# A change to a kernel

A Trainium2 kernel in Tile. Each change is traced through the code before it is run; then its result is given, and at the end why.

## The inputs

From the reference program:

~~~python
D_MODEL = 1024
BATCH = 1
SEQ = 256
DEPTH = 2
D_FF = 2816
DSA_HEADS = 4
DSA_HEAD_DIM = 128
IDX_HEADS = 8
IDX_DIM = 64
TOPK_MAX = 256
RWKV_HEADS = 8
RWKV_HEAD_DIM = 64
RWKV_WIDTH = RWKV_HEADS * RWKV_HEAD_DIM
DECAY_LORA = 64
AAA_LORA = 64
GATE_LORA = 128
RWKV_GN_EPS = 64e-5
DIFF_HEADS = 4
DIFF_QK_DIM = 64
DIFF_V_DIM = 2 * DIFF_QK_DIM
N_BRANCH = 3
BRANCH_WIDTH = 512
Q_BLOCK = 128
NORM_EPS = 1e-6
A_QKV = DSA_HEADS * DSA_HEAD_DIM
A_IQ = IDX_HEADS * IDX_DIM
DSA_SEGMENTS = (A_QKV, A_QKV, A_QKV, A_IQ, IDX_DIM, IDX_HEADS)
RWKV_SEGMENTS = (RWKV_WIDTH, RWKV_WIDTH, RWKV_WIDTH, DECAY_LORA, AAA_LORA, GATE_LORA)
DIFF_SEGMENTS = (DIFF_HEADS * 2 * DIFF_QK_DIM, DIFF_HEADS * 2 * DIFF_QK_DIM, DIFF_HEADS * DIFF_V_DIM)
GATE_COLS = N_BRANCH * D_MODEL
GROUP_SEGMENTS = (sum(DSA_SEGMENTS), sum(RWKV_SEGMENTS), sum(DIFF_SEGMENTS), GATE_COLS)
D_IN = sum(GROUP_SEGMENTS)
RWKV_STREAM = sum(RWKV_SEGMENTS)
kernel_name = 'hybrid_dsa_rwkv7_diffattn_block'
~~~

The reference program's inputs, by name, type and shape:

~~~text
x: float32 [1, 256, 1024]
ffn1_norm_pre: float32 [2, 1024]
ffn1_norm_post: float32 [2, 1024]
ffn1_w_gate: float32 [2, 1024, 2816]
ffn1_w_up: float32 [2, 1024, 2816]
ffn1_w_down: float32 [2, 2816, 1024]
mix_norm_pre: float32 [2, 1024]
mix_norm_post: float32 [2, 1024]
w_in: float32 [2, 1024, 8520]
rwkv_mu: float32 [2, 1792]
rwkv_w0: float32 [2, 512]
rwkv_w_up: float32 [2, 64, 512]
rwkv_a0: float32 [2, 512]
rwkv_a_up: float32 [2, 64, 512]
rwkv_g_up: float32 [2, 128, 512]
rwkv_k_k: float32 [2, 512]
rwkv_k_a: float32 [2, 512]
rwkv_r_k: float32 [2, 512]
rwkv_ln_w: float32 [2, 512]
rwkv_ln_b: float32 [2, 512]
diff_lambda_q1: float32 [2, 64]
diff_lambda_k1: float32 [2, 64]
diff_lambda_q2: float32 [2, 64]
diff_lambda_k2: float32 [2, 64]
diff_subln: float32 [2, 128]
w_branch: float32 [2, 3, 512, 1024]
w_out: float32 [2, 1024, 1024]
ffn2_norm_pre: float32 [2, 1024]
ffn2_norm_post: float32 [2, 1024]
ffn2_w_gate: float32 [2, 1024, 2816]
ffn2_w_up: float32 [2, 1024, 2816]
ffn2_w_down: float32 [2, 2816, 1024]
~~~

## The kernel

This version passes the check below. Parts that the changes do not touch are left out, as marked.

~~~python
import math
from contextlib import ExitStack, contextmanager
import numpy as np
import concourse.bass as bass
from concourse import mybir
F32 = mybir.dt.float32
F32R = mybir.dt.float32r
I32 = mybir.dt.int32
AF = mybir.ActivationFunctionType
OP = mybir.AluOpType
AX = mybir.AxisListType
D = 1024
T = 256
DEPTH = 2
FF = 2816
EPS = 1e-6
RING = 4
EXTRA = 7
WARM = 13, 6
LAG = 2
SHARE = 3
PLACE = {"ffn1": 8, "mix": 48, "ffn2": 8}
GN_EPS = 64e-5
CDEC = math.exp(-0.5)
C_Q, C_K, C_V, C_QI, C_KI = 0, 512, 1024, 1536, 2048
C_RW = 2120
C_DQ, C_DK, C_DV = 3912, 4424, 4936
C_G = 5448
NEG = -1.0e30
LOW = -3.0e38
USED = -3.4e38
class Block:
    def __init__(self, tc, ins, out, ctx):
        self.tc, self.nc, self.ins, self.out = tc, tc.nc, ins, out
        self.cst = self.pool(ctx, "cst")
        self.xp = self.pool(ctx, "xp")
        self.x = [None, None]
        self.hp = self.pool(ctx, "hp")
        self.rawp = self.pool(ctx, "rawp", 2)
        self.pool(ctx, "line").tile([128, 16], F32, name="line")
        self.ring = self.pool(ctx, "ring", RING)
        self.prm = self.pool(ctx, "prm")
        self.gbp = self.pool(ctx, "gbp", 2)
        self.junk = self.pool(ctx, "junk", 2)
        self.sq = self.pool(ctx, "sq", 1)
        self.st = self.pool(ctx, "st", 4)
        self.pool(ctx, "line2").tile([128, 8], F32, name="line")
        self.dr = self.pool(ctx, "dr", 2, space=bass.MemoryType.DRAM)
        self.acc = self.pool(ctx, "acc", 3, space=bass.MemoryType.PSUM)
        self.rwp = self.pool(ctx, "rwp", 3, space=bass.MemoryType.PSUM)
        self.atp = self.pool(ctx, "atp", 2, space=bass.MemoryType.PSUM)
        self.turn = self.splits = self.share = 0
        self.later, self.jobs = [], []
        self.last = self.tr = self.dma = self.after_load = self.small = None
        self.first = ()
        self.consts = self.constants()
        next(self.consts)
    def pool(self, ctx, name, bufs=1, **kw):
        if "space" not in kw:
            kw["reuse_waits"] = "tile"
        return ctx.enter_context(self.tc.tile_pool(name=name, bufs=bufs, **kw))
    def pn(self):
        return self.tc.high_priority(offset=6000000)
    def p0(self):
        return self.tc.high_priority(offset=4000000)
    def pe(self):
        return self.tc.high_priority(offset=3000000)
    def p1(self):
        return self.tc.high_priority(offset=2000000)
    @contextmanager
    def behind(self, *ins):
        with ExitStack() as c:
            for i in ins:
                if i is not None:
                    c.enter_context(self.tc.issue_after(i.ins))
            yield
    def bank(self, pool, name="ps"):
        return pool.tile([128, 512], F32, name=name, tag="b")
    def wide(self):
        self.turn += 1
        return self.bank((self.acc, self.rwp)[self.turn % 2])
    def constants(self):
        nc, c = self.nc, self.cst
        def t(shape, name, dt=F32):
            return c.tile(shape, dt, name=name)
        jz = self.gbp.tile([128, D], F32, name="jf", tag="gb")
        nc.vector.memset(jz[:, 128:384], 0.0)
        self.zero = jz[:, 128:384].bitcast(mybir.dt.bfloat16)
        jf = jz[:, :128]
        with self.pn():
            nc.gpsimd.iota(jf, pattern=[[1, 128]], base=0, channel_multiplier=-1, allow_small_or_imprecise_dtypes=True)
        def cmp(name, op):
            m = t([128, 128], name)
            nc.vector.tensor_scalar(m, jf, 0.0, None, op0=op)
            return m
        with self.pn():
            self.ident = cmp("ident", OP.is_equal)
        self.one = t([128, 1], "one")
        nc.vector.memset(self.one, 1.0)
        self.mhalf = t([128, 8], "mhalf")
        nc.vector.memset(self.mhalf, -0.5)
        yield
        self.mstrict = cmp("mstrict", OP.is_lt)
        self.mT = t([128, 2, 128], "mT")
        nc.vector.tensor_scalar(self.mT[:, 0, :], jf, 0.0, None, op0=OP.is_gt)
        nc.vector.tensor_scalar(self.mT[:, 1, :], jf, 0.0, None, op0=OP.is_ge)
        def blk(d, m):
            nc.gpsimd.memset(m, 1.0)
            v = m.rearrange("p (b c) -> p b c", c=d)
            nb = 128 // d
            nc.gpsimd.affine_select(out=v, in_=v, compare_op=OP.is_ge, fill=0.0, base=0,
                                    pattern=[[-d, nb], [0, d]], channel_multiplier=1)
            nc.gpsimd.affine_select(out=v, in_=v, compare_op=OP.is_ge, fill=0.0, base=d - 1,
                                    pattern=[[d, nb], [0, d]], channel_multiplier=-1)
            return m
        b64 = blk(64, t([128, 128], "blk64"))
        self.diag16 = blk(16, t([128, 128], "blk16"))
        self.bd = b64
        self.lev = [self.diag16, blk(32, t([128, 128], "blk32")), b64]
        self.even = t([128, 4, 2, 16], "even")
        nc.vector.memset(self.even, 0.0)
        d8 = self.diag16.rearrange("p (b x) -> p b x", x=16)
        nc.vector.tensor_add(self.even[:, :, 0, :], d8[:, 0:4], d8[:, 4:8])
        self.bones = t([128, 2], "bones")
        nc.vector.tensor_copy(self.bones, b64.rearrange("p (h c) -> p h c", c=64)[:, :, 0])
        self.id2 = t([64, 128], "id2")
        nc.vector.tensor_copy(self.id2[:, 0:64], self.ident[0:64, 0:64])
        nc.vector.tensor_copy(self.id2[:, 64:128], self.ident[0:64, 0:64])
        def causal(name, keep, fill):
            m = t([128, 256], name)
            nc.gpsimd.memset(m, keep)
            nc.gpsimd.affine_select(out=m[:, 128:256], in_=m[:, 128:256], compare_op=OP.is_ge, fill=fill, base=0,
                                    pattern=[[-1, 128]], channel_multiplier=1)
            return m
        self.cmS = causal("cmS", 0.0, LOW)
        t([128, 8], "line")
    def keep_warm(self, n):
        with self.pn(), self.behind(self.tr):
            ps = self.bank(self.acc)
            for _ in range(n):
                self.nc.tensor.matmul(ps, self.zero[:, :128], self.zero, start=True, stop=True)
    def tick(self):
        for job in list(self.jobs):
            with self.p1(), self.behind(self.last, self.small):
                if next(job, job) is job:
                    self.jobs.remove(job)
    def drain(self, *jobs):
        while any(j in self.jobs for j in jobs):
            self.tick()
    def start(self, job):
        self.jobs.append(job)
        return job
    def mm(self, *a, **k):
        self.small = self.nc.tensor.matmul(*a, **k)
    def tpose(self, *a, **k):
        self.small = self.nc.tensor.transpose(*a, **k)
    def load(self, src, k, n):
        raw = self.rawp.tile([128, 2048], F32, name="raw", tag="raw")
# ... lines 159 to 169 left out
    def split(self, src, k, n, pool=None):
        pool = pool or self.ring
        hi = pool.tile([128, 1024], F32R, name="wh", tag="wh")[:, :k * n].rearrange("p (k n) -> p k n", n=n)
        lo = pool.tile([128, 1024], F32R, name="wl", tag="wl")[:, :k * n].rearrange("p (k n) -> p k n", n=n)
        with self.p0(), self.behind(*(self.first if self.last is None else ())):
            self.splits += 1
            pair = self.split_to(hi, lo, src, self.nc.gpsimd if self.share and self.splits % self.share == 0 else None)
        if self.last is None:
            self.first = pair
        return hi, lo
    def split_to(self, hi, lo, src, engine=None):
        return self.nc.scalar.copy(hi, src), (engine or self.nc.vector).tensor_sub(lo, src, hi.bitcast(F32))
    def mm3(self, ps, xh, xl, wh, wl, first, last, weights_stationary):
        mm = self.nc.tensor.matmul
        if weights_stationary:
            mm(ps, wh, xl, start=first, stop=False)
            mm(ps, wh, xh, start=False, stop=False)
            self.last = mm(ps, wl, xh, start=False, stop=last)
        else:
            mm(ps, xl, wh, start=first, stop=False)
            mm(ps, xh, wh, start=False, stop=False)
            self.last = mm(ps, xh, wl, start=False, stop=last)
    def run_skew(self, steps, head=0, tail=0):
        n = len(steps)
        order = [(t, i) for t in range(2) for i in range(head)]
        order += [(t, i) for i in range(head, n - tail) for t in range(2)]
        order += [(t, i) for t in range(2) for i in range(n - tail, n)]
        held = {}
        for j, (t, i) in enumerate(order):
            if self.later and (head and j == head - 1 or tail and j == len(order) - 1):
                self.later.pop(0)()
            if t == 0:
                wait = RING <= i < head or i >= n - tail
                held[i] = steps[i][0](self.extra if wait else self.ring)
            steps[i][1](t, held[i])
            self.tick()
    def steps_b(self, rows, n, ksteps, xk, psum, done=None):
        per = max(1, min(1024 // n, ksteps))
        steps, ps, raws = [], {}, {}
        nb = (n + 511) // 512
        def mk(k0):
            def ld(pool):
                if k0 % (2 * per) == 0:
                    kk = min(2 * per, ksteps - k0)
                    raws[0] = self.load(rows(k0, kk), kk, n)
                o = k0 % (2 * per)
                return self.split(raws[0][:, o:o + per, :], per, n, pool)
            def go(t, w):
                if k0 == 0:
                    ps[t] = [psum() for _ in range(nb)]
                for kk in range(per):
                    xh, xl = xk(k0 + kk, t)
                    for b in range(nb):
                        c0, c1 = b * 512, min(n, b * 512 + 512)
                        self.mm3(ps[t][b][:, :c1 - c0], xh, xl, w[0][:, kk, c0:c1], w[1][:, kk, c0:c1],
                                 k0 + kk == 0, k0 + kk == ksteps - 1, False)
                if k0 + per == ksteps and done is not None:
                    done(t, ps[t])
            return ld, go
        for k0 in range(0, ksteps, per):
            steps.append(mk(k0))
        return steps
    def load_a(self, w, c0, n):
        return self.load(w[:, c0:c0 + n], 8, n)
    def gemm_a(self, raw, n, ps):
        for j in range((n + 127) // 128):
            m = min(128, n - j * 128)
            wh, wl = self.split(raw[:, :, j * 128:j * 128 + m], 8, m)
            for k in range(8):
                self.mm3(ps[:m, j * 256:(j + 1) * 256], self.hh[:, k, :], self.hl[:, k, :],
                         wh[:, k, :], wl[:, k, :], k == 0, k == 7, True)
                if k % 8 == 7:
                    self.tick()
# ... lines 243 to 256 left out
    def bcast(self, row, n, pool, tag, name):
        g = pool.tile([128, n], F32, name=name, tag=tag)
        with self.p0(), self.behind(self.dma):
            self.nc.sync.dma_start(g, bass.AP(tensor=row.tensor, offset=row.offset, ap=[[0, 128], [1, n]]))
        return g
    def rstd(self, parts, width):
        nc = self.nc
        ss = self.st.tile([128, 2], F32, name="ss")
        s = 1.0 / math.sqrt(width)
        for i, p in enumerate(parts):
            j = self.sq.tile([128, 512], mybir.dt.bfloat16, name="junk")
            nc.scalar.activation(j, p, AF.Square, scale=s, accum_out=ss[:, i:i + 1])
        r = self.st.tile([128, 1], F32, name="rstd")
        nc.vector.tensor_scalar(r, ss[:, 0:1], ss[:, 1:2], EPS, op0=OP.add, op1=OP.add)
        nc.gpsimd.tensor_tensor(r, r, self.mhalf[:, 0:1], op=OP.pow)
        return r
    def pre_norm(self, t):
# ... lines 274 to 283 left out
        with self.pn():
            xs = [self.x[t][:, h * 512:(h + 1) * 512] for h in range(2)]
            r = self.rstd(xs, D)
            for h in range(2):
                xn = self.junk.tile([128, 512], F32, name="xn")
                nc.vector.scalar_tensor_tensor(xn, xs[h], r, g[:, h * 512:(h + 1) * 512], op0=OP.mult, op1=OP.mult)
                xns.append(xn)
        def rest():
            with self.pn(), self.behind(self.last):
                for h in range(2):
                    ps = self.bank(self.atp).rearrange("p (k c) -> p k c", c=128)
                    for k in range(4):
                        self.tr = nc.tensor.transpose(ps[:, k, :], xns[h][:, k * 128:(k + 1) * 128], self.ident)
                    sl = (slice(None), slice(h * 4, h * 4 + 4), slice(t * 128, t * 128 + 128))
                    pair = self.split_to(self.hh[sl], self.hl[sl], ps)
                if self.last is None:
                    self.first = pair
# ... lines 301 to 304 left out
    def new_h(self):
        o = PLACE[self.phases[0][0]]
        self.h = self.hp.tile([128, 16 * T + 40], F32R, name="h")[:, o - 8:o - 8 + 16 * T].rearrange(
            "p (k a c) -> p k a c", k=8, a=2)
        self.hl, self.hh = self.h[:, :, 0, :], self.h[:, :, 1, :]
    def hx(self, k, t):
        s = slice(t * 128, t * 128 + 128)
        return self.hh[:, k, s], self.hl[:, k, s]
    def post_norm(self, t, ps, g, factor):
        nc = self.nc
        with self.pn():
            r = self.rstd(ps, D)
            for h in range(2):
                s = slice(h * 512, h * 512 + 512)
                y = self.junk.tile([128, 512], F32, name="xn")
                nc.vector.scalar_tensor_tensor(y, ps[h], r, g[:, s], op0=OP.mult, op1=OP.mult)
                nc.vector.scalar_tensor_tensor(self.x[t][:, s], y, factor, self.x[t][:, s], op0=OP.mult, op1=OP.add)
                if not self.phases:
                    nc.sync.dma_start(self.out[0, t * 128:t * 128 + 128, s], self.x[t][:, s])
        self.pre_norm(t)
    def ffn(self, l, p, ctx):
# ... lines 326 to 330 left out
        gh = [gp.tile([128, 2, T], F32R, name=f"gh{i}") for i in range(11)]
        gl = [gp.tile([128, 2, T], F32R, name=f"gl{i}") for i in range(11)]
        gate = {}
        def gate_done(t, ps):
            gate[t] = ps[0]
        def up_done(t, ps):
            with self.p1():
                a = self.junk.tile([128, 512], F32, name="xn")
                nc.scalar.activation(a, gate[t], AF.Silu)
                nc.vector.tensor_mul(a, a, ps[0])
                tr = self.bank(self.atp).rearrange("p (k c) -> p k c", c=128)
                for k in range(4):
                    nc.tensor.transpose(tr[:, k, :], a[:, k * 128:(k + 1) * 128], self.ident)
                for q in range(2):
                    s = slice(t * 128, t * 128 + 128)
                    self.split_to(gh[q][:, :, s], gl[q][:, :, s], tr[:, 2 * q:2 * q + 2, :])
        def rows(w):
            return lambda k0, k: w[k0 * 128:(k0 + k) * 128, 0:512]
        acc = self.wide
        self.run_skew(self.steps_b(rows(wg), 512, 8, self.hx, acc, gate_done)
                      + self.steps_b(rows(wu), 512, 8, self.hx, acc, up_done), head=8 if self.last is not None else 4)
        for b in range(2, 11):
            rg = self.load_a(wg, b * 256, 256)
            ru = self.load_a(wu, b * 256, 256)
            a, u = self.junk.tile([128, 512], F32, name="xn"), up.tile([128, 512], F32, name="un")
# ... lines 356 to 363 left out
        def gx(k, t):
            s = slice(t * 128, t * 128 + 128)
            return gh[k // 2][:, k % 2, s], gl[k // 2][:, k % 2, s]
        self.run_skew(self.steps_b(lambda k0, k: wd[k0 * 128:(k0 + k) * 128, :], D, 22, gx, acc,
                                   lambda t, ps: self.post_norm(t, ps, gpost, 0.5)), tail=EXTRA)
    def params(self, l):
        nc, ins, prm = self.nc, self.ins, self.prm
        rows = self.ep.tile([128, 512], F32, name="prow", tag="s")[:34, :128]
        r = 0
        with self.p0(), self.behind(self.dma):
# ... lines 374 to 376 left out
            self.wau = prm.tile([128, 512], F32, name="wau")
            nc.sync.dma_start(self.wau[0:64, :], ins["rwkv_w_up"][l])
            nc.sync.dma_start(self.wau[64:128, :], ins["rwkv_a_up"][l])
            self.gup = prm.tile([128, 512], F32, name="gup")
# ... lines 381 to 385 left out
        lq = self.ep.tile([128, 512], F32, name="lq", tag="s")[:, :256].rearrange("p (a c) -> p a c", c=64)
# ... lines 387 to 390 left out
        with self.p1():
            ps = self.bank(self.atp)
            nc.tensor.transpose(ps[:, :34], rows, self.ident[:34, :34])
            col = prm.tile([128, 34], F32, name="col")
# ... lines 395 to 397 left out
            self.omu = prm.tile([128, 14], F32, name="omu")
            nc.vector.tensor_scalar(self.omu, self.mu, -1.0, 1.0, op0=OP.mult, op1=OP.add)
            self.oka = prm.tile([128, 4], F32, name="oka")
            nc.vector.tensor_scalar(self.oka, self.k_a, -1.0, 1.0, op0=OP.mult, op1=OP.add)
            self.rkb = prm.tile([128, 4, 2], F32, name="rkb")
            nc.vector.tensor_tensor(self.rkb, self.bones[:, None, :].to_broadcast([128, 4, 2]),
                                    self.r_k[:, :, None].to_broadcast([128, 4, 2]), op=OP.mult)
            pr = self.ep.tile([128, 512], F32, name="lpr", tag="s")[:, :128].rearrange("p (a c) -> p a c", c=64)
            lv = lq.rearrange("p (a b) c -> p a b c", b=2)
            nc.vector.tensor_tensor(pr, lv[:, :, 0, :], lv[:, :, 1, :], op=OP.mult)
            e = prm.tile([128, 2], F32, name="lam2")
            nc.vector.tensor_reduce(e, pr, axis=AX.X, op=OP.add)
            self.lam2 = e
    def mixer(self, l, ctx):
# ... lines 412 to 415 left out
        for t in range(2):
            d = self.dr.tile([128, D], F32, name=f"xd{t}")
            nc.sync.dma_start(d, self.x[t])
            xd.append(d)
        acc = lambda: self.bank(self.acc)
        va, vd = (self.xp.tile([128, 2, 512], F32, name=n, tag=tag) for n, tag in (("va", "x0"), ("vd", "x1")))
        def rows(c0):
            return lambda k0, k: w[k0 * 128:(k0 + k) * 128, c0:c0 + 512]
        def keep(dst):
            def f(t, ps):
                with self.pe():
                    nc.scalar.copy(dst[:, t, :], ps[0])
            return f
        wb = ins["w_branch"][l]
        gates, mx, kept = {}, {}, {}
        def gate(n, t, h):
            if n != 1 and (n, h) != (0, 0):
                return self.ep.tile([128, 512], F32, name="g", tag="s")
            key, o = (n, t if n == 1 else 0), h if n == 1 else t
            if not o:
                kept[key] = (self.tp.tile([128, 1024], F32, name="g1", tag="qk", bufs=4) if n == 1 else
                             self.xp.tile([128, 1024], F32, name="g0", tag="x0"))
            return kept[key][:, o * 512:o * 512 + 512]
        def gate_steps(n, h, acc=acc):
            def gate_done(t, ps):
                with self.pe():
                    gates[n, t, h] = gate(n, t, h)
                    nc.scalar.copy(gates[n, t, h], ps[0])
            return self.steps_b(rows(C_G + n * D + h * 512), 512, 8, self.hx, acc, gate_done)
        self.ep = self.pool(ctx, "ep", 10, side="right")
# ... lines 446 to 453 left out
        self.tp = self.pool(c2, "tp", 2)
# ... lines 455 to 460 left out
        def cols(c0, tag):
            d = self.tp.tile([128, 4, T], F32, name=tag, tag="qk", bufs=4)
            for b in range(2):
                raw = self.load_a(w, c0 + b * 256, 256)
                ps = acc()
                self.gemm_a(raw, 256, ps)
                with self.pe():
                    nc.scalar.copy(d[:, 2 * b:2 * b + 2, :], ps.rearrange("p (j c) -> p j c", c=T))
            return d
        self.gp = None
        st = {}
        self.share = SHARE
        st["qi"] = cols(C_QI, "qi")
        raw = self.load_a(w, C_KI, 72)
        ps = acc()
        self.gemm_a(raw, 72, ps)
        with self.pe():
            st["kw"] = self.tp.tile([128, 512], F32, name="kw", tag="rl", bufs=1)[:72, :T]
# ... lines 479 to 482 left out
        st["k"] = cols(C_K, "k")
        self.run_skew(self.steps_b(rows(C_DV), 512, 8, self.hx, acc, keep(vd)))
        st["dq"] = cols(C_DQ, "dq")
        while "scored" not in st:
# ... lines 487 to 489 left out
        for n, h in ((1, 0), (1, 1), (0, 0), (0, 1), (2, 1)):
            self.run_skew(gate_steps(n, h))
        self.share = 0
        self.drain(rwkv)
        c1.__exit__(None, None, None)
        self.gp = self.pool(ctx, "gp", side="right")
        def pieces(y):
            return lambda k, t: tuple(p[k // 2][:, k % 2, t * 128:t * 128 + 128] for p in y)
        yb = self.new_y(self.gp)
        with self.p1():
            for i in range(2):
                self.split_to(yb[0][i], yb[1][i], st["yb"][:, 2 * i:2 * i + 2, :])
        def proj_steps(n, y, prev=None, last=False, acc=acc):
            def proj_done(h):
                def f(t, ps):
                    with self.p1():
                        g = gates[n, t, h]
                        nc.vector.tensor_mul(g, g, ps[0])
                        if prev is not None:
                            nc.vector.tensor_add(g, g, gates[prev, t, h])
                        if last:
                            tr = self.bank(self.atp).rearrange("p (k c) -> p k c", c=128)
                            for k in range(4):
                                nc.tensor.transpose(tr[:, k, :], g[:, k * 128:(k + 1) * 128], self.ident)
                            mx[t, h] = [self.ep.tile([128, 4, 128], F32R, name=n, tag="s") for n in ("mh", "ml")]
                            self.split_to(*mx[t, h], tr)
                return f
            out = []
            for h in range(2):
                src = lambda k0, k, h=h: wb[n, k0 * 128:(k0 + k) * 128, h * 512:h * 512 + 512]
                out += self.steps_b(src, 512, 4, pieces(y), acc, proj_done(h))
            return out
        self.drain(dsa, diff)
        with self.p1(), self.behind(self.exp):
            for g in gates.values():
                nc.scalar.activation(g, g, AF.Sigmoid)
        self.run_skew(proj_steps(1, yb))
        self.run_skew(proj_steps(0, st["ya"], prev=1))
        for t in range(2):
            self.x[t] = self.xp.tile([128, D], F32, name=f"xr{t}", tag=f"x{t}")
            nc.sync.dma_start(self.x[t], xd[t])
        gpost = self.bcast(ins["mix_norm_post"][l], D, self.gbp, "gb", "gpost")
        c2.__exit__(None, None, None)
        self.extra = self.pool(ctx, "extra", EXTRA)
        steps = proj_steps(2, st["yc"], prev=0, last=True, acc=self.wide)
        wo = ins["w_out"][l]
        steps += self.steps_b(lambda k0, k: wo[k0 * 128:(k0 + k) * 128, :], D, 8,
                              lambda k, t: tuple(p[:, k % 4, :] for p in mx[t, k // 4]), self.wide,
                              lambda t, ps: self.post_norm(t, ps, gpost, 1.0))
        self.run_skew(steps, tail=EXTRA)
    def new_y(self, pool):
        return [[pool.tile([128, 2, T], F32R, name=n, tag="y", bufs=8 if pool is self.gp else 4) for _ in range(2)]
                for n in ("yh", "yl")]
    def softmax(self, lm, n, S, name):
        nc = self.nc
        nm = self.st.tile([128, 4], F32, name="nm" + name)
        sm = self.st.tile([128, 4], F32, name="sm" + name)
        nc.vector.tensor_reduce(nm[:, :n], lm, axis=AX.X, op=OP.max, negate=True)
        for i in range(n):
            self.exp = nc.scalar.activation(lm[:, i, :], lm[:, i, :], AF.Exp, bias=nm[:, i:i + 1], accum_out=sm[:, i:i + 1])
        nc.vector.reciprocal(sm[:, :n], sm[:, :n])
        return sm
    def dsa(self, st, va):
        nc = self.nc
        qi, kw = st["qi"], st["kw"]
        ki = self.tp.tile([128, T], F32, name="ki", bufs=1)
        ps = self.bank(self.atp)
        self.mm(ps[:, :T], self.id2, kw[0:64, :], start=True, stop=True)
        nc.scalar.copy(ki, ps[:, :T])
        wi = self.tp.tile([128, 2, 8], F32, name="wi", bufs=1)
        ps = self.bank(self.atp)
        for t in range(2):
            self.tpose(ps[:, t * 8:t * 8 + 8], kw[64:72, t * 128:t * 128 + 128], self.ident[64:72, 64:72])
        nc.scalar.mul(wi, ps[:, :16].rearrange("p (t h) -> p t h", h=8), 8 ** -0.5)
        sel = []
        for t in range(2):
            S = 128 * (t + 1)
            o = 256 - S
            ts = slice(t * 128, t * 128 + 128)
            sc = self.tp.tile([128, S], F32, name="sc", tag="sc", bufs=2)
            for g in range(2):
# ... lines 571 to 576 left out
                for b, ps in enumerate(pss):
                    rl = self.tp.tile([128, 512], F32, name="rl", tag="rl", bufs=1)[:, :2 * S].rearrange("p (j s) -> p j s", s=S)
# ... lines 579 to 584 left out
            for _ in range(8):
                m8 = self.st.tile([128, 8], F32, name="m8")
# ... lines 587 to 595 left out
        pt0 = self.tp.tile([128, 4, T], F32, name="pt0", tag="pt0", bufs=1)
        pt1 = self.tp.tile([128, 4, 128], F32, name="pt1", tag="pt1", bufs=1)
        for t in range(2):
            S = 128 * (t + 1)
            ts = slice(t * 128, t * 128 + 128)
            lm = self.tp.tile([128, 1024], F32, name="lm", tag="lm", bufs=1)[:, :4 * S].rearrange("p (j s) -> p j s", s=S)
            for h2 in range(2):
                yield
                ps = self.bank(self.atp)[:, :2 * S].rearrange("p (j s) -> p j s", s=S)
                for j in range(2):
                    self.mm(ps[:, j, :], q[:, 2 * h2 + j, ts], k[:, 2 * h2 + j, :S], start=True, stop=True)
                nc.vector.scalar_tensor_tensor(lm[:, 2 * h2:2 * h2 + 2, :], ps, 128 ** -0.5,
                                               sel[t][:, None, :].to_broadcast([128, 2, S]), op0=OP.mult, op1=OP.add)
            rs = self.softmax(lm, 4, S, "a")
            for h in range(4):
                nc.scalar.mul(lm[:, h, :], lm[:, h, :], rs[:, h:h + 1])
            for _ in range(LAG + t):
                yield
            for s in range(t + 1):
                yield
                ps = self.bank(self.atp).rearrange("p (h c) -> p h c", c=128)
                for h in range(4):
                    self.tpose(ps[:, h, :], lm[:, h, s * 128:s * 128 + 128], self.ident)
                nc.scalar.copy(pt0[:, :, ts] if s == 0 else pt1, ps)
        y = st["ya"] = self.new_y(self.y2)
        for h2 in range(2):
            yield
            ps = self.bank(self.atp).rearrange("p (j c) -> p j c", c=T)
            for j in range(2):
                h = 2 * h2 + j
                hs = slice(h * 128, h * 128 + 128)
                self.mm(ps[:, j, :], va[:, 0, hs], pt0[:, h, :], start=True, stop=False)
                self.mm(ps[:, j, 128:], va[:, 1, hs], pt1[:, h, :], start=False, stop=True)
            self.split_to(y[0][h2], y[1][h2], ps)
        st["attended"] = True
    def diff(self, st, vd):
        nc = self.nc
        while "attended" not in st:
            yield
        q, k = st["dq"], st["dk"]
        e = self.lam2
        with self.behind(self.exp):
            nc.scalar.activation(e, e, AF.Exp)
        yts = []
        lam = self.prm.tile([128, 1], F32, name="lam")
        nc.vector.tensor_scalar(lam, e[:, 0:1], e[:, 1:2], self.li, op0=OP.subtract, op1=OP.add)
        for t in range(2):
            S = 128 * (t + 1)
            o = 256 - S
            ts = slice(t * 128, t * 128 + 128)
            pt0 = self.tp.tile([128, 4, 128], F32, name="dpt0", tag="pt0", bufs=1)
            pt1 = self.tp.tile([128, 4, 128], F32, name="dpt1", tag="pt1", bufs=1) if t else None
            for h2 in range(2):
                lm = self.tp.tile([128, 1024], F32, name="lm", tag="lm", bufs=1)[:, :4 * S].rearrange(
# ... lines 650 to 652 left out
                for j in range(2):
                    for mp in range(2):
                        rw = slice(mp * 64, mp * 64 + 64)
                        self.mm(pss[mp][:, j, :], q[rw, 2 * h2 + j, ts], k[rw, 2 * h2 + j, :S], start=True, stop=True)
                for mp, ps in enumerate(pss):
                    nc.vector.scalar_tensor_tensor(lm[:, 2 * mp:2 * mp + 2, :], ps, 0.125,
                                                   self.cmS[:, None, o:].to_broadcast([128, 2, S]),
                                                   op0=OP.mult, op1=OP.add)
                rs = self.softmax(lm, 4, S, "d")
                for j in range(2):
                    p0, p1 = lm[:, j, :], lm[:, 2 + j, :]
                    nc.vector.tensor_scalar(p1, p1, rs[:, 2 + j:3 + j], lam, op0=OP.mult, op1=OP.mult)
                    nc.vector.scalar_tensor_tensor(p0, p0, rs[:, j:j + 1], p1, op0=OP.mult, op1=OP.subtract)
# ... lines 666 to 680 left out
            ss = self.st.tile([128, 4], F32, name="dss")
            for h in range(4):
                j = self.sq.tile([128, 512], mybir.dt.bfloat16, name="junk")
# ... lines 684 to 686 left out
            yt = self.junk.tile([128, 512], F32, name="yt", tag="xn").rearrange("p (h c) -> p h c", c=128)
# ... lines 688 to 691 left out
        for _ in range(2 * LAG):
# ... lines 693 to 704 left out
    def rwkv_in(self, w, l, st):
        nc = self.nc
        def shifted(dst, m0):
            raw = self.load_a(w, C_RW + m0 * 128, 256)
            ps = self.bank(self.acc)
            self.gemm_a(raw, 256, ps)
            with self.pe():
                for j in range(2):
                    z, p = dst[j], ps[:, j * T:(j + 1) * T]
                    nc.scalar.mul(z, p, self.omu[:, m0 + j:m0 + j + 1])
                    nc.vector.scalar_tensor_tensor(z[:, 1:T], p[:, 0:T - 1], self.mu[:, m0 + j:m0 + j + 1], z[:, 1:T],
                                                   op0=OP.mult, op1=OP.add)
        wa = self.rs.tile([128, T], F32, name="wa", bufs=1)
        sg = self.rs.tile([128, T], F32, name="sg", bufs=1)
        shifted([wa, sg], 12)
        strip = self.rs.tile([128, 16, 16], F32, name="strip", tag="q", bufs=8)
        halves = [dict(hf=hf, sg=sg) for hf in range(2)]
        self.start(self.rwkv_lora(halves, wa, sg))
        for hf, h in enumerate(halves):
            for n, m0 in (("k", 4), ("v", 8), ("r", 0)):
                d = self.ep.tile([128, 2, T], F32, name=n, tag="s")
# ... lines 726 to 729 left out
        def job():
            yield from self.rwkv_pre(halves[1], strip)
            while "ready" not in halves[0]:
                yield
            Z = yield from self.rwkv_solve(list(zip(halves[0]["up"], halves[1]["up"])), strip)
            yield from self.rwkv(halves, Z, l, st)
        return self.start(job())
    def rwkv_lora(self, halves, wa, sg):
        nc = self.nc
        nc.scalar.activation(wa[0:64, :], wa[0:64, :], AF.Tanh)
        nc.scalar.activation(sg, sg, AF.Sigmoid)
        for hf, h in enumerate(halves):
            yield
            if hf:
                pair = self.yp.tile([128, 4, T], F32, name="lora", tag="yb")
                h["sw"], h["a"] = pair[:, 0:2, :], pair[:, 2:4, :]
            else:
                for n in ("sw", "a"):
                    h[n] = self.ep.tile([128, 2, T], F32, name=n, tag="s")
            pss = [self.bank(self.rwp).rearrange("p (j c) -> p j c", c=T) for _ in range(2)]
            for j in range(2):
                pr = 2 * hf + j
                for ps, rows in zip(pss, (slice(0, 64), slice(64, 128))):
                    self.mm(ps[:, j, :], self.wau[rows, pr * 128:pr * 128 + 128], wa[rows, :],
                                     start=True, stop=True)
            for dst, ps, bias in ((h["sw"], pss[0], self.w0), (h["a"], pss[1], self.a0)):
                for j in range(2):
                    nc.scalar.activation(dst[:, j, :], ps[:, j, :], AF.Sigmoid, bias=bias[:, 2 * hf + j:2 * hf + j + 1])
    def rwkv_pre(self, h, strip):
        nc = self.nc
        hf, r, k, v, sw, a = (h[n] for n in ("hf", "r", "k", "v", "sw", "a"))
        E = lambda name: self.ep.tile([128, 2, T], F32, name=name, tag="s")
        vt = h["vt"] = self.rs.tile([128, 2, 256], F32, name="vt", bufs=2)
        ps = self.bank(self.rwp).rearrange("p (c j x) -> p c j x", c=2, j=2)
        for c in range(2):
            for j in range(2):
                self.tpose(ps[:, c, j, :], v[:, j, c * 128:c * 128 + 128], self.ident)
        nc.scalar.copy(vt, ps.rearrange("p c j x -> p c (j x)"))
        kk = E("kk")
        for j in range(2):
            nc.scalar.mul(kk[:, j, :], k[:, j, :], self.k_k[:, 2 * hf + j:2 * hf + j + 1])
        sq = E("sq")
        nc.scalar.activation(sq, kk, AF.Square)
        for _ in range(LAG):
            yield
        nb = self.bank(self.rwp)
        for c in range(2):
            for j in range(2):
                self.mm(nb[:, c * 4 + j * 2:c * 4 + j * 2 + 2], sq[:, j, c * 128:c * 128 + 128], self.bones,
                                 start=True, stop=True)
        rn = self.st.tile([128, 8], F32, name="rn")
        nc.vector.tensor_scalar_max(rn, nb[:, :8], 1e-24)
        nc.gpsimd.tensor_tensor(rn, rn, self.mhalf, op=OP.pow)
        rnb = [self.rs.tile([128, 256], F32, name="rnb", tag="q", bufs=8) for _ in range(2)]
        for c in range(2):
            nc.gpsimd.tensor_copy(rnb[c].rearrange("p (h x) -> p h x", x=64),
                                  rn[:, c * 4:c * 4 + 4, None].to_broadcast([128, 4, 64]))
        kp = E("kp")
        for j in range(2):
            i = 2 * hf + j
            nc.vector.tensor_scalar(kp[:, j, :], a[:, j, :], self.k_a[:, i:i + 1], self.oka[:, i:i + 1],
                                    op0=OP.mult, op1=OP.add)
        nc.vector.tensor_mul(kp, kp, k)
        rk = E("rk")
        nc.vector.tensor_mul(rk, r, kp)
        for _ in range(2 * LAG):
            yield
        nb = self.bank(self.rwp)
        for c in range(2):
            for j in range(2):
                self.mm(nb[:, c * 4 + j * 2:c * 4 + j * 2 + 2], rk[:, j, c * 128:c * 128 + 128],
                                 self.rkb[:, 2 * hf + j, :], start=True, stop=True)
        bn = h["bn"] = self.rs.tile([128, 8], F32, name="bn", bufs=2)
        nc.vector.tensor_copy(bn, nb[:, :8])
        cs = E("cs")
        for j in range(2):
            for c in range(2):
                s = slice(c * 128, c * 128 + 128)
                nc.vector.tensor_tensor_scan(cs[:, j, s], self.one.to_broadcast([128, 128]), sw[:, j, s], 0.0,
                                             op0=OP.mult, op1=OP.add)
        cm = self.rs.tile([128, 4], F32, name="cm", bufs=2)
        c4 = cs.rearrange("p j (c x) -> p (j c) x", x=128)
        nc.vector.tensor_copy(cm, c4[:, :, 63])
        nc.vector.tensor_tensor(c4, c4, cm[:, :, None].to_broadcast([128, 4, 128]), op=OP.subtract)
        nc.vector.tensor_sub(sw, cs, sw)
        sp = h["sp"] = self.rs.tile([128, 2], F32, name="sp", bufs=2)
        cmv = cm.rearrange("p (j c) -> p j c", c=2)
        dsum = self.rs.tile([128, 2], F32, name="dsum", bufs=2)
        nc.vector.tensor_add(dsum, cs[:, :, 127], cmv[:, :, 1])
        yield
        ps = self.bank(self.rwp).rearrange("p (j c) -> p j c", c=T)
        for j in range(2):
            for c in range(2):
                self.tpose(ps[:, j, c * 128:c * 128 + 128], rnb[c][:, j * 128:j * 128 + 128], self.ident)
        nc.vector.tensor_mul(kk, kk, ps)
        nc.vector.tensor_mul(a, a, kk)
        nc.scalar.activation(sp, dsum, AF.Exp, scale=-CDEC)
        e2 = E("e2")
        nc.scalar.activation(e2, cs, AF.Exp, scale=CDEC)
        nc.scalar.activation(sw, sw, AF.Exp, scale=-CDEC)
        nc.scalar.activation(cs, cs, AF.Exp, scale=-CDEC)
        bk = self.gbp.tile([128, 2, 2, T], F32, name=f"bk{hf}", tag="gb")
        beta, kappa = h["beta"], h["kappa"] = bk[:, 0], bk[:, 1]
        nc.vector.tensor_mul(beta, a, e2)
        ar = h["ar"] = [self.arp.tile([128, 2, 2, 128], F32, name=f"ar{c}", tag="s") for c in range(2)]
        for c in range(2):
            s = slice(c * 128, c * 128 + 128)
            nc.vector.scalar_tensor_tensor(ar[c][:, :, 0, :], kk[:, :, s], -1.0, sw[:, :, s], op0=OP.mult, op1=OP.mult)
        for _ in range(2 * LAG):
            yield
        h["up"] = [self.lp.tile([128, 4, 128], F32, name=f"up{i}", tag="s") for i in range(3)]
        yield
        pss = [self.bank(self.rwp).rearrange("p (u x) -> p u x", x=128) for _ in range(2)]
        for u in range(4):
            c, j = u // 2, u % 2
            for b in range(2):
                rw = slice(b * 64, b * 64 + 64)
                self.mm(pss[b][:, u, :], ar[c][rw, j, 0, :], beta[rw, j, c * 128:c * 128 + 128], start=True, stop=True)
        for b, ps in enumerate(pss):
            if b:
                yield
            L = self.lp.tile([128, 4, 128], F32, name="L", tag="s")
            nc.vector.tensor_tensor(L, ps, self.mstrict[:, None, :].to_broadcast([128, 4, 128]), op=OP.mult)
            tmp = self.lp.tile([128, 4, 128], F32, name="tmp", tag="s")
            nc.vector.tensor_tensor(tmp, L, self.diag16[:, None, :].to_broadcast([128, 4, 128]), op=OP.mult)
            q = 2 * hf + b
            nc.vector.tensor_reduce(strip[:, 4 * q:4 * q + 4, :], tmp.rearrange("p u (g x) -> p u x g", x=16),
                                    axis=AX.X, op=OP.add)
# ... lines 858 to 862 left out
        for c in range(2):
            s = slice(c * 128, c * 128 + 128)
            nc.vector.tensor_tensor(ar[c][:, :, 1, :], r[:, :, s], cs[:, :, s], op=OP.mult)
        h["ready"] = True
    def rwkv_solve(self, Ls, strip):
        nc = self.nc
        S = lambda name: self.rs.tile([128, 16, 16], F32, name=name, tag="q", bufs=8)
        d1 = self.dr.tile([16, 128, 16], F32, name="d1")
# ... lines 871 to 875 left out
        for i in range(1, 16):
            p = pr[:, :i, :i]
            nc.vector.tensor_tensor(p, X[:, :i, :i].rearrange("p j c -> p c j"),
                                    lb[:, i:i + 1, :i].to_broadcast([128, i, i]), op=OP.mult)
            nc.vector.tensor_reduce(X[:, i, :i], p, axis=AX.X, op=OP.add)
            if i % 2 == 0:
                    yield
        nc.vector.tensor_copy(XT, X.rearrange("p i c -> p c i"))
        d2 = self.dr.tile([16, 128, 16], F32, name="d2")
        nc.sync.dma_start(d2.rearrange("u (b i) c -> (u b) i c", i=16), XT)
        zs = S("zs")
        nc.sync.dma_start(zs, d2.rearrange("u t c -> t u c"))
        d3 = self.dr.tile([1024, 16], F32, name="d3")
        nc.sync.dma_start(d3.rearrange("(b i) c -> b i c", i=16), X[0:128:2])
        xs = self.rs.tile([128, 8, 16], F32, name="xs", tag="q", bufs=8)
        nc.sync.dma_start(xs, d3.rearrange("(v p) c -> p v c", p=128))
        d16 = self.diag16.rearrange("p (b x) -> p b x", x=16)[:, None, :, :].to_broadcast([128, 4, 8, 16])
        even = self.even.rearrange("p b h x -> p (b h) x")[:, None].to_broadcast([128, 4, 8, 16])
        Zs, Ts = [], []
        yield
        for q in range(4):
            Zs.append(self.ep.tile([128, 4, 128], F32, name="Z", tag="s"))
            nc.vector.tensor_tensor(Zs[q].rearrange("p u (g x) -> p u g x", x=16),
                                    zs[:, 4 * q:4 * q + 4, None, :].to_broadcast([128, 4, 8, 16]), d16, op=OP.mult)
            if q < 2:
                Ts.append(self.ep.tile([128, 4, 128], F32, name="T", tag="s"))
                nc.gpsimd.tensor_tensor(Ts[q].rearrange("p v (g x) -> p v g x", x=16),
                                        xs[:, 4 * q:4 * q + 4, None, :].to_broadcast([128, 4, 8, 16]), even, op=OP.mult)
            yield
        for i, mask in enumerate(self.lev):
# ... lines 906 to 909 left out
            for g in range(2):
                yield
                if i:
                    zc = self.ep.tile([128, 4, 128], F32, name="zc", tag="s")
                    for e in range(2):
                        nc.scalar.copy(flat(zc, e), half(Zs[2 * g + e], 0))
                    ps = self.bank(self.rwp).rearrange("p (v x) -> p v x", x=128)
                    for n in range(4):
# ... lines 918 to 920 left out
                for n in range(4):
                    u = 2 * (n % 2)
                    self.mm(ps[:, n, :], Ls[i][g][:, n, :], half(Zs[2 * g + n // 2][:, u:u + 2], 1),
                                     start=True, stop=True)
                W = self.lp.tile([128, 4, 128], F32, name="W", tag="s")
                nc.vector.tensor_tensor(W, ps, mask[:, None].to_broadcast([128, 4, 128]), op=OP.mult)
                Ws.append(W)
            for g in range(2):
                yield
                m = 64 if i == 2 else 128
                ps = self.bank(self.rwp).rearrange("p (v x) -> p v x", x=128)
                for n in range(4):
# ... lines 933 to 937 left out
    def rwkv(self, halves, Z, l, st):
        nc = self.nc
        L4 = lambda name: self.lp.tile([128, 512], F32, name=name, tag="s")
        Q = lambda name: self.rs.tile([128, 256], F32, name=name, tag="q", bufs=8)
        psb = lambda: self.bank(self.rwp)
        for hf, h in enumerate(halves):
# ... lines 944 to 966 left out
        for c in range(2):
# ... lines 968 to 1015 left out
            for hf, h in enumerate(halves):
# ... lines 1017 to 1029 left out
                mean = self.st.tile([128, 4], F32, name="mean")
# ... lines 1031 to 1036 left out
                var = self.st.tile([128, 4], F32, name="var")
# ... lines 1038 to 1050 left out
        for _ in range(2 * LAG):
            yield
        y = st["yb"] = self.yp.tile([128, 4, T], F32, name="yb", tag="yb")
        for hf, h in enumerate(halves):
# ... lines 1055 to 1060 left out
def hybrid_block(tc, ins, out, phases=None):
    nc = tc.nc
    with ExitStack() as ctx:
# ... lines 1064 to 1067 left out
        def load_x(t):
            b.x[t] = b.xp.tile([128, D], F32, name=f"x{t}", tag=f"x{t}")
            with b.p0():
                nc.sync.dma_start(b.x[t], x[t * 128:t * 128 + 128, :])
        def second():
            with b.behind(*b.first):
                b.pre_norm(1)
            b.later.pop()()
# ... lines 1076 to 1079 left out
        b.after_load = lambda: load_x(1)
# ... lines 1081 to 1087 left out
_INS = ["x", "ffn1_norm_pre", "ffn1_norm_post", "ffn1_w_gate", "ffn1_w_up", "ffn1_w_down", "mix_norm_pre",
# ... lines 1089 to 1092 left out
_OUTS = [((1, T, D), "float32")]
def kernel(**inputs):
# ... lines 1095 to 1101 left out
    for name in _INS:
        a = _np.ascontiguousarray(inputs[name])
        arrays[f"in_{name}_dram"] = a
        args[name] = nc.dram_tensor(f"in_{name}_dram", a.shape, _mybir.dt.from_np(a.dtype), kind="ExternalInput").ap()
    outs = []
    for i, (shape, dtype) in enumerate(_OUTS):
        dt = _mybir.dt.from_np(_np.dtype(dtype))
        outs.append(nc.dram_tensor(f"out_{i}_dram", shape, dt, kind="ExternalOutput").ap())
# ... lines 1110 to 1114 left out
~~~

## The check

Each version is built for the chip and then run in the instruction-level simulator with its race detector on. The run must end, and the outputs must be finite and agree with the reference within bounds. A version can fail by a data race, a semaphore race, a deadlock, NaN or inf, wrong values, a read of memory that it has not written, or a refusal by the build. The simulator fills memory that was never written with NaN and refuses most reads of bytes that still belong to an earlier tile. Tile gives a tile its slot at its first write; tiles of one tag take their slots in the order in which the code first writes them, while other ready work may be reordered; a deadlock over slots is found when the kernel is built.

## Change 1, to the kernel above

~~~diff
--- before.py
+++ after.py
@@ -51,7 +51,7 @@
         self.atp = self.pool(ctx, "atp", 2, space=bass.MemoryType.PSUM)
         self.turn = self.splits = self.share = 0
         self.later, self.jobs = [], []
-        self.last = self.tr = self.dma = self.after_load = self.small = None
+        self.last = self.tr = self.dma = self.after_load = self.small = self.attended = None
         self.first = ()
         self.consts = self.constants()
         next(self.consts)
@@ -519,19 +519,21 @@
                 src = lambda k0, k, h=h: wb[n, k0 * 128:(k0 + k) * 128, h * 512:h * 512 + 512]
                 out += self.steps_b(src, 512, 4, pieces(y), acc, proj_done(h))
             return out
+        with self.p1(), self.behind(self.exp):
+            for n in range(3):
+                for (m, _, _), g in gates.items():
+                    if m == n:
+                        nc.scalar.activation(g, g, AF.Sigmoid)
+        self.run_skew(proj_steps(0, st["ya"]))
+        self.run_skew(proj_steps(1, yb, prev=0))
         self.drain(dsa, diff)
-        with self.p1(), self.behind(self.exp):
-            for g in gates.values():
-                nc.scalar.activation(g, g, AF.Sigmoid)
-        self.run_skew(proj_steps(1, yb))
-        self.run_skew(proj_steps(0, st["ya"], prev=1))
         for t in range(2):
             self.x[t] = self.xp.tile([128, D], F32, name=f"xr{t}", tag=f"x{t}")
             nc.sync.dma_start(self.x[t], xd[t])
         gpost = self.bcast(ins["mix_norm_post"][l], D, self.gbp, "gb", "gpost")
         c2.__exit__(None, None, None)
         self.extra = self.pool(ctx, "extra", EXTRA)
-        steps = proj_steps(2, st["yc"], prev=0, last=True, acc=self.wide)
+        steps = proj_steps(2, st["yc"], prev=1, last=True, acc=self.wide)
         wo = ins["w_out"][l]
         steps += self.steps_b(lambda k0, k: wo[k0 * 128:(k0 + k) * 128, :], D, 8,
                               lambda k, t: tuple(p[:, k % 4, :] for p in mx[t, k // 4]), self.wide,
@@ -626,7 +628,7 @@
                 hs = slice(h * 128, h * 128 + 128)
                 self.mm(ps[:, j, :], va[:, 0, hs], pt0[:, h, :], start=True, stop=False)
                 self.mm(ps[:, j, 128:], va[:, 1, hs], pt1[:, h, :], start=False, stop=True)
-            self.split_to(y[0][h2], y[1][h2], ps)
+            self.attended = self.split_to(y[0][h2], y[1][h2], ps)[1]
         st["attended"] = True
     def diff(self, st, vd):
         nc = self.nc
@@ -765,11 +767,10 @@
             for j in range(2):
                 self.tpose(ps[:, c, j, :], v[:, j, c * 128:c * 128 + 128], self.ident)
         nc.scalar.copy(vt, ps.rearrange("p c j x -> p c (j x)"))
-        kk = E("kk")
+        kk, sq = E("kk"), E("sq")
+        kks = [self.k_k[:, 2 * hf + j:2 * hf + j + 1] for j in range(2)]
         for j in range(2):
-            nc.scalar.mul(kk[:, j, :], k[:, j, :], self.k_k[:, 2 * hf + j:2 * hf + j + 1])
-        sq = E("sq")
-        nc.scalar.activation(sq, kk, AF.Square)
+            nc.scalar.activation(sq[:, j, :], k[:, j, :], AF.Square, scale=kks[j])
         for _ in range(LAG):
             yield
         nb = self.bank(self.rwp)
@@ -821,7 +822,8 @@
         for j in range(2):
             for c in range(2):
                 self.tpose(ps[:, j, c * 128:c * 128 + 128], rnb[c][:, j * 128:j * 128 + 128], self.ident)
-        nc.vector.tensor_mul(kk, kk, ps)
+        for j in range(2):
+            nc.vector.scalar_tensor_tensor(kk[:, j, :], k[:, j, :], kks[j], ps[:, j, :], op0=OP.mult, op1=OP.mult)
         nc.vector.tensor_mul(a, a, kk)
         nc.scalar.activation(sp, dsum, AF.Exp, scale=-CDEC)
         e2 = E("e2")
@@ -895,8 +897,9 @@
         yield
         for q in range(4):
             Zs.append(self.ep.tile([128, 4, 128], F32, name="Z", tag="s"))
-            nc.vector.tensor_tensor(Zs[q].rearrange("p u (g x) -> p u g x", x=16),
-                                    zs[:, 4 * q:4 * q + 4, None, :].to_broadcast([128, 4, 8, 16]), d16, op=OP.mult)
+            with self.behind(self.attended):
+                nc.vector.tensor_tensor(Zs[q].rearrange("p u (g x) -> p u g x", x=16),
+                                        zs[:, 4 * q:4 * q + 4, None, :].to_broadcast([128, 4, 8, 16]), d16, op=OP.mult)
             if q < 2:
                 Ts.append(self.ep.tile([128, 4, 128], F32, name="T", tag="s"))
                 nc.gpsimd.tensor_tensor(Ts[q].rearrange("p v (g x) -> p v g x", x=16),
~~~

### Trace

1. The hunks, in order.
 - `__init__`: adds `self.attended = None`.
 - `mixer`: the sigmoids move ahead of `self.drain(dsa, diff)` and run by branch number. Projection 0 runs first without `prev`, then projection 1 with `prev=0`. The drain follows both. The last projection takes `prev=1` where it took `prev=0`. Buffers: gates in `ep` tag `s`, `xp` tag `x0`, `tp` tag `qk`; y tiles; `acc` banks.
 - `dsa`: keeps element `[1]` of `split_to`, the Vector subtraction.
 - `rwkv_pre`, squares: `sq` comes from `k` with `scale=kks[j]`; the two writes of `kk` go. Tag `s` of `ep`.
 - `rwkv_pre`, later: `kk` is first written by `scalar_tensor_tensor` from `k`, `kks[j]` and a PSUM bank of `rwp`.
 - `rwkv_solve`: the Vector multiply that writes each `Zs[q]` gets an ordering edge behind `self.attended`.

2. `__init__` and `behind`. The code has `if i is not None`, so a None from a layer where attention is not yet traced adds nothing. In layer 1 the name may hold layer 0's instruction, an earlier one, so the edge still points backwards.

3. `self.attended`. `split_to` returns `(scalar.copy, tensor_sub)`, and index 1 is a Vector instruction when `engine` is None, as here. The edge is from a later Vector multiply to an earlier Vector subtraction. Can this close a ring? The subtraction needs `ps` from matmuls over `va`, `pt0` and `pt1`, plus a slot from `self.y2`. None of those printed operands comes from `Zs`. `zs` and `d16` are inputs of the multiply only. The edge adds order and removes no data wait.

4. The squares. Old: `kk = k * k_k`, then `Square(kk)`. New: `Square(scale * k)` with the per-partition scale `self.k_k[:, 2*hf+j : +1]`, shape [128,1]. The Trainium skill's ScalarE page gives `func(scale * in + bias)` and allows a [128,1] pointer operand. For hf=0 the columns are 0 and 1; for hf=1 they are 2 and 3, as before. Both j write, so all of `sq` is defined before the `bones` matmuls.

5. The new `kk`. For j=0,1 it computes `(k * k_k) * ps[:, j, :]`. `ps` is [128,2,256] and each half is filled by the two transposes c=0,1. There is one PSUM tensor input; `k` is in SBUF and the scalar pointer is in `prm`. This keeps the rule of at most one PSUM tensor input. The output is SBUF float32. Does anything read `kk` before this? The printed intermediate users are `sq` (now from `k`), `kp` (from `a`, `k`), `rk` and `cs`. None reads `kk`. `a *= kk` and `ar` come after. The values equal the old product apart from rounding.

6. Slots of `ep` tag `s`, 10 buffers. Was `k` released earlier in the old code? Its last printed read was `tensor_mul(kp, kp, k)`; now it is the `kk` product. Old live set of this half while `cs` is made: r, sw, a, kk, kp, cs = 6. New: r, k, sw, a, kp, cs = 6. At `kk`: r, k, sw, a, kp, cs, kk = 7; `k` ends there, so `e2` makes 7 again. Old at `e2`: r, sw, a, kk, kp, cs, e2 = 7. At the start, old had `kk` and `sq` both live with k; new has `sq` alone. `kk` takes its slot at its first write, after `cs`, so requesting it early costs nothing. Closed, with the count equal or lower.

7. Sigmoids. Keys are `(n, t, h)`, and `(m, _, _)` unpacks the key. Every gate with n in 0..2 is visited exactly once. The printed loop makes (1,0), (1,1), (0,0), (0,1), (2,1); the call for (2,0) is not printed, as part of `mixer` is left out. `gates` is complete here if it was complete at the old place, unless the drained jobs made gates; the printed parts of `dsa` and `diff` make none.

8. `st["ya"]` before the drain. `st["ya"]` is assigned in `dsa` and must exist when `proj_steps(0, st["ya"])` is evaluated. `drain(rwkv)` ticks every job until rwkv ends. rwkv has over ten yields in the solve, more in the levels, and `2 * LAG` at its end; dsa, unless it has ended by then, ticks beside it and in five gate runs of four steps by two t. The starting point of dsa is left out, but the printed wait on `"scored"` precedes the gate runs. After scoring, the printed yields of dsa are 4 logit yields, LAG + t = 2 and 3, three transpose yields and two output yields: 14. The gate runs alone give 5 × 4 × 2 = 40 ticks. Both y halves are therefore written before the read.

9. Arithmetic. After projection 0: g0 = s0·p0. After projection 1: g1 = s1·p1 + g0. Projection 2 adds g1. The sum is that of the old code in another order. Shapes [128,512] agree.

10. Where g1 lives. `gate`: for n == 1 the tile is `self.tp.tile([128, 1024], ..., tag="qk", bufs=4)`, one per t. `self.tp = self.pool(c2, "tp", 2)`. Then comes `c2.__exit__(None, None, None)`, then `self.extra = self.pool(ctx, "extra", EXTRA)`, and only then are the steps with `prev=1` run. Their done functions execute `tensor_add(g, g, gates[prev, t, h])`: four reads of `tp` tiles after that pool has ended. The old code read `gates[0, t, h]` here, which sits in `xp` (h=0) or `ep` (h=1), both still open.

11. Do the reads at least precede the new owner's writes in the code? Projection 2 has 2 × (4/2) = 4 steps, `w_out` has 8, n = 12, and the tail of 7 puts steps 5 to 11 in `extra`. The g1 reads are at steps 1 and 3. In text order they come first, but the splits run under `p0`, at offset 4000000, above the `p1` reads at 2000000. Only a wait on g1's release would hold them back. The pool was closed before these reads existed; whether a release made later covers them is not settled by the printed lines. `extra` wants 7 × 2 × 4 KiB = 56 KiB, and it is opened just after `tp` is given up.

12. The `x0` chain. Old: `xr0` had to wait for the last read of g0 in projection 2. New: g0 is last read in projection 1, before `xr0` is requested. This is easier, and no fault.

13. Moved drain. `diff` now interleaves with projection 0. It uses `tp`, still open, and `acc` banks belong to the projections while the printed parts of `diff` name none. `drain` still precedes `c2.__exit__` and the use of `st["yc"]`.

14. Weighing. Steps 2 to 9, 12 and 13 close. Step 10 remains: live g1 data is read from a pool already ended, whose space is given to `extra`. The likeliest first sign is a refused read of bytes that have another owner. A refusal at build or a pass, if releases follow the last reader across a pool's end, are both possible. The forecast is a stale-owner read, with moderate confidence.

Verdict before the run: it reads memory that it has not written, or goes out of bounds (chance of passing: 42 in 100).

### Result

The version deadlocked.

~~~text
DeadlockException: Deadlock detected!
Tile sq_2815 (needed by I-2816, InstActivation from kernel.py::773) is waiting for a slot of tag 's' of pool 'ep' (bufs=10); all of that tag's slots are held by a_2341, cs_2795, g_1871, g_1924, k_2223, k_2535, kp_2654, r_2471, r_2692, sw_2340.
Tile xr1_4767 (needed by I-4768, InstDMACopy from kernel.py::532) is waiting for a slot of tag 'x1' of pool 'xp' (bufs=1); all of that tag's slots are held by vd_1759.
Tile g1_3763 (needed by I-3764, InstTensorCopy from kernel.py::443) is waiting for a slot of tag 'qk' of pool 'tp' (bufs=4); all of that tag's slots are held by dk_3453, dq_3310, k_2944, q_2756.
Tile ps_3829 (needed by I-3830, InstMatmult from kernel.py::189) is waiting for a slot of tag 'b' of pool 'acc' (bufs=3); all of that tag's slots are held by ps_3625, ps_3639, ps_3811.
Tile wh_4064 (needed by I-4066, InstTensorCopy from kernel.py::181) is waiting for a slot of tag 'wh' (without tag= or offset=, a tile's tag is its name) of pool 'ring' (bufs=4); all of that tag's slots are held by wh_3807, wh_3867, wh_3937, wh_3971.
Tile raw_4232 (needed by I-4233, InstDMACopy from kernel.py::164) is waiting for a slot of tag 'raw' (without tag= or offset=, a tile's tag is its name) of pool 'rawp' (bufs=2); all of that tag's slots are held by raw_4062, raw_4140.
If the tiles on a line above must be live at the same time, raise bufs= for their tag or give some of them another tag.
  line 1113, in kernel: with _tile.TileContext(nc) as tc:
~~~

## Trying a fix

`sq_2815` waits for one of the 10 slots of tag `s`. `cs_2795` is older, so this is likely the second half's `sq`; the first half's `a_2341`, `cs_2795`, `k_2223`, `kp_2654`, `r_2471` and `sw_2340` hold six, `k_2535` and `r_2692` two, gates `g_1871` and `g_1924` two. Step 6 counted one half alone. The old `kk` was written before `cs`, so `ar` could free it and `sw`. `kk, sq = E("kk"), E("sq")` with the late first write puts the first half's `kk` behind `sq_2815` in the tag's order: `sq_2815` needs a slot that only work after `kk` frees. The other five lines of the message likely follow from this. The late product needs storage already held; `k`, whose last printed read it is, supplies it without an eleventh slot.

~~~diff
--- before.py
+++ after.py
@@ -768,5 +768,5 @@
                 self.tpose(ps[:, c, j, :], v[:, j, c * 128:c * 128 + 128], self.ident)
         nc.scalar.copy(vt, ps.rearrange("p c j x -> p c (j x)"))
-        kk, sq = E("kk"), E("sq")
+        kk, sq = k, E("sq")
         kks = [self.k_k[:, 2 * hf + j:2 * hf + j + 1] for j in range(2)]
         for j in range(2):
~~~

The product overwrites `k` element for element after `sq` and `kp` have read it, so no new slot is requested, and `sw` and `k` can be freed by `ar` for the second half. Counts do not exceed the old ones. Risks: a left-out reader of the original `k`, unlikely since a longer-lived `k` would have overfilled the old ten slots, and step 10's reads of `tp` tiles after its exit, which the deadlock may have hidden. Chance of passing: 64 in 100.

The patched version passed the check.

The run confirms that writing the product into `k` lets the build order the instructions, and the outputs agree with the reference; the patched version was not run on a chip. It cures the fault and gives up only a separate tile for `kk`. That no left-out line reads the original `k` was inferred; the pass supports it. The reads of step 10 remain, and the check does not object to them.

## Why change 1 failed

The deciding rule comes from the check's text: a tile gets its slot at its first write, and tiles of one tag are first written in code order, here across both halves' jobs. Before the change `tensor_mul(kk, kk, ps)` worked in place on a tile that already had its slot, so `ar` could be written and two slots freed without a request to a full tag.

On a chip. The build stops while the instructions are being ordered, so no program exists and nothing reaches a chip.

The trace in hindsight. Step 6 went wrong: "`kk` takes its slot at its first write, after `cs`, so requesting it early costs nothing. Closed, with the count equal or lower." It never placed the other half's tiles in the tag's order. The equal peak of seven at `e2` was true, but at the product itself the count of this half rose from six to seven. Step 14 then forecast a stale-owner read, which is not what the build reported.

The printed `job()` runs `rwkv_pre(halves[1], strip)` and only then waits for `"ready"` in `halves[0]`, so the halves interleave. Half 0 yields LAG + 2 * LAG = 6 times before it makes `cs`, then once more before kk, which leaves room for the other half's `sq` to come between. The line that starts half 0's job is left out, but the message fixes the order: `sq_2815` is numbered after `cs_2795`, and no `kk` is among the ten holders.

Step 10's suspicion, g1 read after `c2.__exit__`, was not borne out: the patched version keeps those reads and passed. The printed lines do not show what orders them before the writes of `extra`. The patched version also keeps the moved drain and the edge on `Zs`, in line with steps 3, 8 and 13.

To carry over. When a tile's first write moves or a tile is kept alive longer, list the tag's first writes of all interleaved jobs in code order. Wherever the tag is full, check that some slot can be freed without a new slot of the same tag that is queued behind the waiting write.
